# A change to a kernel

A Trainium2 kernel in Tile. Each change is traced through the code before it is run; then its result is given, and at the end why.

## The inputs

From the reference program:

~~~python
D_MODEL = 1024
BATCH = 1
SEQ = 1024
DEPTH = 2
GRID_W = 64
CTX_LEN = 256
N_MIXERS = 2
N_LRU_LAYERS = (DEPTH + 1) // 2
N_ATTN_LAYERS = DEPTH // 2
LRU_WIDTH = D_MODEL
LRU_BLOCKS = 8
LRU_BLOCK_W = LRU_WIDTH // LRU_BLOCKS
CONV_W = 4
LRU_C = 8.0
HEAD_DIM = 128
N_HEADS = D_MODEL // HEAD_DIM
N_KV_HEADS = 2
GROUP = N_HEADS // N_KV_HEADS
WINDOW = 128
QBLOCK = 128
QKV_WIDTH = (N_HEADS + 2 * N_KV_HEADS) * HEAD_DIM
ROPE_BASE = 10000.0
N_EXPERTS = 16
EXPERT_FF = 1024
CAPACITY_FACTOR = 2
NORM_EPS = 1e-6
NEG_INF = -1e30
kernel_name = "hybrid_rglru_swa_ecmoe_diffusion"
_drawn_inputs = setup_inputs
def setup_inputs(seed: int = 0) -> dict:
    key = jax.random.key(seed)
    ks = jax.random.split(key, 24)
    f32 = jnp.float32
    nrm = lambda k, shape, s: jax.random.normal(k, shape, f32) * s
    u = jax.random.uniform(ks[12], (N_LRU_LAYERS, 2, LRU_WIDTH), f32, minval=0.9, maxval=0.999)
    p = u ** (1.0 / LRU_C)
    lru_lambda = jnp.log(p) - jnp.log1p(-p)
    return {
        "x": nrm(ks[0], (BATCH, SEQ, D_MODEL), 1.0),
        "c": nrm(ks[1], (BATCH, D_MODEL), 1.0),
        "ctx": nrm(ks[2], (BATCH, CTX_LEN, D_MODEL), 1.0),
        "c_ctx": nrm(ks[3], (D_MODEL,), 1.0),
        "ada_w": nrm(ks[4], (DEPTH, D_MODEL, 6 * D_MODEL), 0.5 * D_MODEL ** -0.5),
        "ada_b": nrm(ks[5], (DEPTH, 6 * D_MODEL), 0.02),
        "norm1_g": 1.0 + nrm(ks[6], (DEPTH, D_MODEL), 0.02),
        "norm2_g": 1.0 + nrm(ks[7], (DEPTH, D_MODEL), 0.02),
        "lru_w_in": nrm(ks[8], (N_LRU_LAYERS, D_MODEL, 2 * LRU_WIDTH), D_MODEL ** -0.5),
        "lru_conv_w": nrm(ks[9], (N_LRU_LAYERS, CONV_W, LRU_WIDTH), CONV_W ** -0.5),
        "lru_conv_b": nrm(ks[10], (N_LRU_LAYERS, LRU_WIDTH), 0.02),
        "lru_gate_w": nrm(ks[11], (N_LRU_LAYERS, 2, LRU_BLOCKS, LRU_BLOCK_W, 2 * LRU_BLOCK_W), LRU_BLOCK_W ** -0.5),
        "lru_gate_b": nrm(ks[13], (N_LRU_LAYERS, 2, LRU_BLOCKS, 2 * LRU_BLOCK_W), 0.02),
        "lru_lambda": lru_lambda,
        "lru_w_out": nrm(ks[14], (N_LRU_LAYERS, LRU_WIDTH, D_MODEL), LRU_WIDTH ** -0.5),
        "attn_w_qkv": nrm(ks[15], (N_ATTN_LAYERS, D_MODEL, QKV_WIDTH), D_MODEL ** -0.5),
        "attn_sink": nrm(ks[16], (N_ATTN_LAYERS, N_HEADS), 0.5),
        "attn_w_o": nrm(ks[17], (N_ATTN_LAYERS, N_HEADS * HEAD_DIM, D_MODEL), (N_HEADS * HEAD_DIM) ** -0.5),
        "moe_router": nrm(ks[18], (DEPTH, D_MODEL, N_EXPERTS), D_MODEL ** -0.5),
        "moe_w_gate": nrm(ks[19], (DEPTH, N_EXPERTS, D_MODEL, EXPERT_FF), D_MODEL ** -0.5),
        "moe_w_up": nrm(ks[20], (DEPTH, N_EXPERTS, D_MODEL, EXPERT_FF), D_MODEL ** -0.5),
        "moe_w_down": nrm(ks[21], (DEPTH, N_EXPERTS, EXPERT_FF, D_MODEL), EXPERT_FF ** -0.5),
        "final_g": 1.0 + nrm(ks[22], (D_MODEL,), 0.02),
    }
def setup_inputs(seed=0):
    import zlib
    import numpy as np
    out = dict(_drawn_inputs(seed))
    spreads = {}
    factors = {'norm1_g': 4.123, 'norm2_g': 7.689, 'lru_gate_b': 8.0, 'attn_sink': 8.0, 'final_g': 2.856}
    for name, (base, spread) in spreads.items():
        noise = np.random.default_rng([zlib.crc32(name.encode()), seed]).standard_normal(out[name].shape)
        drawn = base * np.exp(spread * noise) if base else spread * noise
        out[name] = __import__('jax').numpy.asarray(drawn.astype(out[name].dtype))
    for name, factor in factors.items():
        out[name] = (out[name] * factor).astype(out[name].dtype)
    return out
~~~

## The kernel

This version passes the check below. Parts that the changes do not touch are left out, as marked.

~~~python
import math
from contextlib import ExitStack
import numpy as np
import concourse.bass as bass
import concourse.tile as tile
from concourse import mybir
from concourse._compat import with_exitstack
F32 = mybir.dt.float32
F32R = mybir.dt.float32r
BF16 = mybir.dt.bfloat16
I32 = mybir.dt.int32
AF = mybir.ActivationFunctionType
OP = mybir.AluOpType
# ... lines 14 to 16 left out
P = 128
D = 1024
KT = 8
SEQ = 1024
CTX = 256
NTOK = SEQ + CTX
NE = 16
# ... lines 24 to 29 left out
A_AT = (2, 3, 5)
X_AT = (3, 4, 5)
class Stream:
    def __init__(self, nc):
        self.nc = nc
        self.src = []
# ... lines 36 to 40 left out
    def add_pool(self, pool, bufs, upto=1 << 30, tag="raw"):
# ... lines 42 to 44 left out
    def fill(self, gate=None):
        while self.loaded < (self.limit or len(self.src)):
# ... lines 47 to 55 left out
            self.nc.sync.dma_start(t, self.src[i])
            self.tile[i] = t
            p[2].append(i)
            self.loaded += 1
    def borrow(self, key, dt=F32R):
        p = next(p for p in self.pools if len(p[2]) < p[1])
        p[2].append(key)
        return p[0].tile([P, 2048], dt, name=str(key), tag=p[4])
    def get(self, i):
        if i >= self.loaded:
            self.fill()
        return self.tile[i]
    def done(self, i):
        for p in self.pools:
            if i in p[2]:
                p[2].remove(i)
        self.done_n.add(i)
        self.fill()
class Ring:
    def __init__(self, *pools):
        self.pools, self.n = pools, {}
    def tile(self, shape, dt, name=None, tag=None, bufs=4):
        n = self.n[tag] = self.n.get(tag, -1) + 1
        k = n % 4 == 3
        return self.pools[k].tile(shape, dt, name=name, tag=tag, bufs=1 if k else 3)
class Parts:
    def __init__(self, tc, es, name, groups, **kw):
        self.of = {}
        for i, tags in enumerate(groups):
            pool = es.enter_context(tc.tile_pool(name=f"{name}{i}", bufs=1, **kw))
            for t in tags.split():
                self.of[t] = pool
        self.last = pool
    def tile(self, shape, dt, name=None, tag=None, **kw):
        return self.of.get(tag, self.last).tile(shape, dt, name=name, tag=tag or name, **kw)
@with_exitstack
def hybrid_kernel(ctx: ExitStack, tc: tile.TileContext, I, out, dbg=None, stop=None):
    nc = tc.nc
    dbg = dbg or {}
    PE, ACT, DVE, POOL = nc.tensor, nc.scalar, nc.vector, nc.gpsimd
# ... lines 96 to 98 left out
    HL = [dram.tile([SEQ, D], F32, name=f"hl{i}") for i in range(2)]
# ... lines 100 to 102 left out
    KD = dram.tile([CTX // P, P, 2, P], F32, name="kd")
    VD = dram.tile([NTOK // P, P, 256], F32, name="vd")
    QT = dram.tile([KT, P, NH, P], F32, name="qt")
    RT = {(l, u): dram.tile([2, D], F32, name=f"rt{l}_{u}") for l in range(2) for u in range(6)}
    cst = ctx.enter_context(tc.tile_pool(name="cst", bufs=1))
    def const(name, shape, dt=F32, src=None, pool=cst, q=None):
        t = pool.tile(shape, dt, name=name, tag=name)
        (q or POOL).dma_start(t, src if src is not None else I[name])
        return t
    st = Stream(nc)
    raw0 = ctx.enter_context(tc.tile_pool(name="raw0", bufs=4))
    st.add_pool(raw0, 4)
    ids = {}
    def plan(key, aps):
        ids[key] = ids.get(key, []) + list(range(len(st.src), len(st.src) + len(aps)))
        st.src.extend(aps)
    def plan_ada(l, u, upto=4):
        plan(("ada", l, u), [I["ada_w"][l, u, c] for c in range(len(ids.get(("ada", l, u), [])), upto)])
# ... lines 121 to 133 left out
    for b in range(L):
        for lu in LRU_FILL.get(b, []):
# ... lines 136 to 141 left out
    def moe_order():
        yield 0, 0
        yield 1, 0
        for e in range(NE):
            last = [(2, e), (1, e + 1)]
            if e + 1 < NE:
                yield 0, e + 1
            for m, x in last if e + 2 < NE else last[::-1]:
                if x < NE:
                    yield m, x
    def plan_moe(l):
        for m, e in moe_order():
            plan(("moe", l, e, m), [I["moe_w"][l, e, m, c] for c in range(4)])
    plan_moe(0)
    plan(("qkv",), [I["w_qkv"][c] for c in range(6)])
    plan(("wo", 1), [I["w_o"][c] for c in range(4)])
    plan(("z1",), [ZT[1][:, :, 0:2 * P].rearrange("b p t -> p b t")])
# ... lines 159 to 167 stand in the diff
            PE.matmul(o[:, a:b], h, wh[:, a:b], start=start, stop=False)
        for a, b in cuts:
            PE.matmul(o[:, a:b], h, wl[:, a:b], start=False, stop=False)
        for a, b in cuts:
            PE.matmul(o[:, a:b], l, wh[:, a:b], start=False, stop=stop)
    def std_of(pool, ss):
        r = pool.tile([P, 1], F32, name="rstd", tag="rstd", bufs=3)
        ACT.activation(r, ss, AF.Sqrt, scale=1.0 / D, bias=epst)
        return r
    def rstd_of(pool, ss):
# ... lines 178 to 180 left out
    def transpose4(pool, src, c0, tag):
        tp = pool.tile([P, 512], F32, name="tp", tag=tag, bufs=2)
        for q in range(4):
            PE.transpose(tp[:, q * P:(q + 1) * P], src[:, c0 + q * P:c0 + (q + 1) * P], ident)
        return tp
    def v4(t):
        return t.rearrange("p (a b) -> p a b", a=4)
    lcol = const("lcol", [P, NB, 11], q=nc.sync)
    st.limit = 1
# ... lines 190 to 192 left out
    st.limit = None
    st.fill()
    late_c = []
    def late(name, shape, dt=F32):
        t = cst.tile(shape, dt, name=name, tag=name)
        late_c.append((t, I[name]))
# ... lines 199 to 203 left out
    slots = {"l": late("slotl", [P, P, KT], BF16), "c": late("slotc", [P, P, 2], BF16)}
    quarter = late("quarter", [P, 1])
    scol = cst.tile([P, KT, 32], F32, name="scol")
    epst = cst.tile([P, 1], F32, name="epst")
    DVE.memset(epst, EPS)
    warm = cst.tile([P, 1], F32, name="warm")
    def ada_steps(l, u, psum, tag, bufs=2):
        ps = psum.tile([P, 512], F32, name=f"ada{l}_{u}", tag=tag, bufs=bufs)
        bias = ada_bias.pop((l, u), None)
        if bias is None:
            bias = cst.tile([P, 2, 256], F32, name="adab", tag="adab", bufs=1)
            ACT.dma_start(bias, I["ada_b"][l, u])
        for c, i in enumerate(ids[("ada", l, u)]):
            w = st.get(i)
            for q in range(2):
                kt = 2 * c + q
                for j in range(4):
                    PE.matmul(ps[32 * j:32 * j + 32, 0:256], scol[:, kt, :],
                              w[:, q * 1024 + j * 256:q * 1024 + (j + 1) * 256],
                              start=(kt == 0), stop=(kt == KT - 1))
            st.done(i)
# ... lines 225 to 229 left out
        if (l, u) not in ((0, 0), (0, 1)):
            for row in range(2):
                POOL.dma_start(RT[l, u][row].rearrange("(j n) -> j n", j=4), r[row:P:32])
# ... lines 233 to 236 left out
    def ada_unit(*a):
        for _ in ada_steps(*a):
            pass
        return ada_res[0]
    def load_row(pool, name, l, u, row, tag=None):
        t = pool.tile([P, D], F32, name=name, tag=tag or name)
        POOL.dma_start(t, RT[l, u][row].partition_broadcast(P))
        return t
    route_c = {}
    def route_load(l):
        rt = cst.tile([P, KT, 32], F32, name=f"router{l}", tag="router")
        POOL.dma_start(rt, I["router"][l])
        cols = cst.tile([P, 2, 2, KT], F32, name=f"rcol{l}", tag="rcol")
        for row in range(2 if l == 0 else 1):
            for k, u in ((0, 4), (1, 3)):
                POOL.dma_start(cols[:, row, k], RT[l, u][row].rearrange("(k p) -> p k", p=P))
# ... lines 253 to 255 left out
    xbp = es_x.enter_context(tc.tile_pool(name="xbp", bufs=1))
# ... lines 257 to 267 left out
    g1c = const("g1c", [P, KT], src=I["norm1_c"])
    identb = late("identb", [P, P], BF16)
    psX = lps.tile([P, 3, 512], F32, name="psx", tag="psx")
    psY = lps.tile([P, 3, 512], F32, name="psy", tag="psy")
    junk = xbp.tile([P, 2 * NTOK], BF16, name="junk", tag="xh")[:, 0:D]
# ... lines 273 to 275 left out
    def x_tile(i):
        return st.get(ids[("x", i // 2)][0])[:, (i % 2) * D:(i % 2 + 1) * D]
# ... lines 278 to 283 left out
        DVE.tensor_scalar(dg[i], ident, r, None, op0=OP.mult)
    def x_turn(i):
        for hh in range(2):
            tp = lps.tile([P, 512], F32, name="tp", tag="misc", bufs=2)
# ... lines 288 to 305 left out
    def proj(ps, w, kts, chunks=(0, 1, 2)):
        h, l = w
        for kt in kts:
# ... lines 309 to 319 left out
    def mod_cols(half):
        res = ada_res[0]
        tp = lps.tile([P, 512], F32, name="tpm", tag="misc", bufs=2)
# ... lines 323 to 325 left out
        k0 = half * 4
        g = g1c[:, k0:k0 + 4].rearrange("p (j s) -> p s j", s=2)
        for row in (1, 0):
# ... lines 329 to 331 left out
    def mod(kts, n):
        a, b = CH[n]
        row = 1 if n == 0 else 0
        kts = list(kts)
        for k, kt in enumerate(kts + [None, None]):
# ... lines 337 to 349 left out
        def tile(*_, **__):
            return psY[:, 2]
# ... lines 352 to 361 left out
        DVE.tensor_scalar(lt[1], lt[0], 2.0, None, op0=OP.add)
# ... lines 363 to 373 left out
        DVE.tensor_scalar(lt[3], lam, 0.0, 8.0, op0=OP.min, op1=OP.mult)
# ... lines 375 to 381 left out
    for _ in range(4):
# ... lines 383 to 396 left out
    for _ in lams:
# ... lines 398 to 400 left out
    for _ in ada:
# ... lines 402 to 456 left out
    def conv_high(b):
        s = state[b]
        s["xh"] = xbp.tile([P, NTOK], F32R, name="xh", tag="xh")
        s["xl"] = xbp.tile([P, NTOK], F32R, name="xl", tag="xl")
# ... lines 461 to 463 left out
        DVE.tensor_tensor(s["xl"], s["xc"][:, 0:N], s["xh"].bitcast(F32), OP.subtract)
# ... lines 465 to 542 left out
    for _ in ada02:
# ... lines 544 to 591 left out
    def out_setup(l, tiles, zpool, get_w, last=None):
        o = Out()
        o.l, o.tiles, o.get_w, o.zpool, o.last = l, tiles, get_w, zpool, last
# ... lines 595 to 598 left out
        o.ps = Parts(tc, o.es, f"pp{l}", ("acc0", "acc1", "acc2", "tp"), space=PSUM)
        o.zpool = zpool or p
        o.rows, o.logits, o.z, o.x, o.acc, o.h2, o.hT, o.part, o.stage = {}, {}, {}, {}, {}, {}, {}, {}, {}
        o.ra, o.rc, o.rstd, o.seen, o.wait, o.fill = {}, {}, {}, set(), [], None
        for kd in {t[0] for t in tiles}:
# ... lines 604 to 607 left out
    def out_rows(o, kd):
        row = 1 if kd == "c" else 0
        for nm, u in (("g1", 2), ("A", 4), ("B", 3)):
            o.rows[kd, nm] = load_row(o.p, f"row{kd}{nm}", o.l, u, row, tag=f"row{nm}")
    def out_router(o, kd):
        row = 1 if kd == "c" else 0
# ... lines 614 to 618 left out
        for kt in range(KT):
# ... lines 620 to 624 left out
        kd, i, c = o.tiles[n]
# ... lines 626 to 633 left out
        kd, i, c = o.tiles[n]
# ... lines 635 to 644 left out
    def out_prod(o, n, kts):
        kts = [kt for kt in kts if (n, kt) not in o.seen]
        o.seen.update((n, kt) for kt in kts)
# ... lines 648 to 651 left out
        for kt in kts:
            h, lo = (zh[:, kt], zl[:, kt]) if kt < o.nz[n] else [t[:, c:c + P] for t in o.last[kt]]
# ... lines 654 to 656 left out
        kd, i, c = o.tiles[n]
# ... lines 658 to 664 left out
        kd, i, c = o.tiles[n]
# ... lines 666 to 673 left out
    def out_route(o, n, stage):
# ... lines 675 to 677 left out
        kd, i, c = o.tiles[n]
# ... lines 679 to 696 left out
        else:
            lo = o.ps.tile([P, 512], F32, name="lo", tag="tp", bufs=2)
# ... lines 699 to 731 left out
    def out_last(o, fill):
        n = len(o.tiles) - 1
        kd, i, c = o.tiles[n]
        halves = [slice(0, 512), slice(512, D)]
# ... lines 736 to 745 left out
        tp = transpose4(o.ps, x, 0, "tp")
        ACT.activation(hT[:, 0:4], v4(tp), AF.Copy)
        tp = transpose4(o.ps, x, 512, "tp")
# ... lines 749 to 762 left out
        o.wait, o.fill = [lambda c=c: finish(c) for c in halves], fill
    def softmax(o, kd, t0, t1, aff=None):
# ... lines 765 to 777 left out
    def topk_steps(o, kd, T, cap):
        p, ps, logits = o.p, o.ps, o.logits[kd]
        Q = T * 16
        f = lambda nm, sh, dt=F32, bufs=1: p.tile(sh, dt, name=nm + kd, tag="tk" + nm, bufs=bufs)
        pst = lambda nm: ps.tile([P, 512], F32, name=nm, tag="tp", bufs=2)
        xp, cm = xperm, cmat
        aff = (o.aff if kd == "l" else softmax(o, kd, 0, T))[:, 0:T]
        wait = lambda: o.wait.pop(0)() if o.wait else None
        yield
        tp = pst("tka")
# ... lines 788 to 800 left out
        src = [aT[:, c] for c in parts]
# ... lines 802 to 853 left out
        DVE.tensor_scalar(gt, aT, thr, 0.0, op0=OP.is_gt, op1=OP.add, accum_out=cnt[:, 0:1])
        DVE.tensor_scalar(eq, aT, thr, 0.0, op0=OP.is_equal, op1=OP.add, accum_out=cnt[:, 1:2])
        DVE.tensor_copy(cnb[:, 0:2], cnt)
        es_ = f("es", [P, P])[0:Q]
        DVE.tensor_tensor_scan(es_, one, eq, 0.0, op0=OP.mult, op1=OP.add)
        yield
        tp = pst("tkc")
# ... lines 861 to 864 left out
        DVE.scalar_tensor_tensor(eq, es_, bud, eq, op0=OP.is_le, op1=OP.mult)
        DVE.tensor_tensor(gt, gt, eq, OP.add)
        DVE.tensor_tensor_scan(es_, one, gt, 0.0, op0=OP.mult, op1=OP.add)
        DVE.tensor_copy(cnb[:, 2:3], es_[:, P - 1:P])
        yield
        tp = pst("tkd")
        PE.matmul(tp[0:Q, 0:1], cm[0:Q, 1, 0:Q], cnb[:, 2:3], start=True, stop=True)
        DVE.tensor_copy(bud, tp[0:Q, 0:1])
        DVE.scalar_tensor_tensor(es_, es_, bud, gt, op0=OP.add, op1=OP.mult)
        yield
        tp = pst("tke")
# ... lines 876 to 882 left out
        for _ in topk_steps(o, "l", KT, 128):
# ... lines 884 to 887 left out
    def moe_split(l):
# ... lines 889 to 891 left out
        def upto(k):
            while todo and todo[-1][0] <= k:
                kk, (m, e, c) = todo.pop()
                i = ids[("moe", l, e, m)][c]
                w = st.get(i)
                pool, nb = (wspl, 4) if l == 0 else (wspA, 3)
                h = pool.tile([P, 2, D], F32R, name="wh", tag="wh", bufs=nb)
                lo = pool.tile([P, 2, D], F32R, name="wl", tag="wl", bufs=nb)
                split(h, lo, w.rearrange("p (a b) -> p a b", a=2))
                sp[kk] = (h, lo)
                if l == 1:
                    st.done(i)
        return {v: k for k, v in enumerate(order)}, sp, upto
    def moe(l, has_ctx, tail, rawx=None, ms=None):
        es2 = ExitStack()
        if l == 1:
            rawy1 = es2.enter_context(tc.tile_pool(name="rawy1", bufs=2))
            st.add_pool(rawy1, 2, ids[("moe", 1, NE - 1, 2)][-1] + 1)
            st.fill(lambda t: ACT.activation(t[:, 0:1], epst, AF.Copy))
        p = Parts(tc, es2, f"mp{l}", ("xgc yc sg a", "xgl ohc ah al yl", ""))
        ps = Parts(tc, es2, f"mps{l}", ("acc", "tp", "accc") if has_ctx else ("acc", "tp"), space=PSUM)
        early = rawx is not None
        if not early:
            rawx = es2.enter_context(tc.tile_pool(name="rawx0", bufs=RAWX[l]))
        kds = ["l", "c"] if has_ctx else ["l"]
        T = {"l": KT, "c": 2}
        oh, meta, xg, X, SG, Act = {}, {}, {}, {}, {}, {}
        rowsrc = {"l": HL[l], "c": HC.rearrange("n (j d) -> (n j) d", j=4)}
        rowdst = {"l": XR[l], "c": XC.rearrange("n (j d) -> (n j) d", j=2)}
        def meta_a(e):
            for kd in kds:
                pool, tag = (cst, "adab") if kd == "l" else (p, "ohc")
                o = pool.tile([P, P, T[kd]], BF16, name="oh" + kd, tag=tag, bufs=1)
                DVE.tensor_tensor(o, slots[kd], tk[kd][0][:, e][:, None, :].to_broadcast([P, P, T[kd]]), OP.is_equal)
                oh[kd, e] = o
        def meta_b(e):
            for kd in kds:
                pt = ps.tile([P, 512], F32, name="mt", tag="tp", bufs=2)
                o = oh[kd, e]
                for i in range(T[kd]):
                    PE.matmul(pt[:, 0:5], o[:, :, i], tk[kd][1][:, i, e], start=(i == 0), stop=(i == T[kd] - 1))
# ... lines 933 to 942 left out
                POOL.indirect_dma_start(out=t, out_offset=None, in_=rowsrc[kd],
# ... lines 944 to 951 left out
                meta[kd, e] = (ix, g)
        def to_stationary(src, nm, bufs):
            h = p.tile([P, KT, P], F32R, name=nm + "h", tag=nm + "h", bufs=bufs)
            lo = p.tile([P, KT, P], F32R, name=nm + "l", tag=nm + "l", bufs=bufs)
            def half(hh):
                tp = transpose4(ps, src, hh * 512, "tp")
                split(h[:, 4 * hh:4 * hh + 4], lo[:, 4 * hh:4 * hh + 4], v4(tp))
            return (h, lo), [lambda: half(0), lambda: half(1)]
        def to_stationary_c(src, nm, n):
            m, w = KT // n, 32 * n
            tp = ps.tile([P, 512], F32, name="tpc", tag="tp", bufs=2)
            for q in range(m):
                PE.transpose(tp[:, q * w:(q + 1) * w], src[:, q * P:(q + 1) * P], ident[0:w, 0:w])
            o = p.tile([P, m, w], F32, name=nm + "c", tag=nm + "c", bufs=2)
            ACT.activation(o, tp[:, 0:256].rearrange("p (a b) -> p a b", a=m), AF.Copy)
            return [o[:, kt % m, 32 * (kt // m):32 * (kt // m) + 32] for kt in range(KT)]
        def joined(t, accc):
            ACT.activation(t, accc[64:128], AF.Copy)
            DVE.tensor_tensor(t, t, accc[0:64], OP.add)
        def prep_x(e):
            X["l", e], steps = to_stationary(xg.pop(("l", e)), "x", 2)
            if has_ctx:
                def c_():
                    X["c", e] = to_stationary_c(xg.pop(("c", e)), "x", 4)
                steps.append(c_)
            return steps
        def prep_a(e, nm="a"):
            Act["l", e], steps = to_stationary(Act["l", e], nm, 1 if nm == "a" else 2)
            if has_ctx:
                def c_():
                    Act["c", e] = to_stationary_c(Act["c", e], "a", 2)
                steps.append(c_)
            return steps
        pos_in, sp, split_upto = ms or moe_split(l)
        AHEAD = 3 if l == 0 else 2
        def matrix(m, e, side, side_c, hooks, after_ctx=None):
            acc = ps.tile([P, D], F32, name="acc", tag="acc", bufs=2)
            accc = ps.tile([P, 512], F32, name="accc", tag="accc", bufs=2) if has_ctx else None
            k0 = pos_in[m, e, 0]
            def ctx_mm(c):
                i = ids[("moe", l, e, m)][c]
                w = st.get(i)
                for j in range(4):
                    r, n = j // 2, j % 2
                    PE.matmul(accc[32 * j:32 * j + 32], side_c[2 * c + r], w[:, r * D + n * 512:r * D + (n + 1) * 512],
                              start=c == 0, stop=c == 3)
                if not (after_ctx and c == 3):
                    st.done(i)
            dead = []
            if after_ctx:
                split_upto(k0 + AHEAD - 1)
                for c in range(4):
                    ctx_mm(c)
                after_ctx(accc)
            for kt in range(KT):
                k = k0 + kt // 2
                if kt % 2 == 0:
                    split_upto(k + AHEAD - (after_ctx is not None))
                    if after_ctx and kt == 2:
                        st.done(ids[("moe", l, e, m)][3])
                h, lo = sp[k]
                mm3(acc, side[0][:, kt], side[1][:, kt], h[:, kt % 2], lo[:, kt % 2], D, kt == 0, kt == KT - 1)
                if has_ctx and not after_ctx and kt % 2:
                    ctx_mm(kt // 2)
                if kt % 2:
                    dead.append(k)
                if kt == KT - 1:
                    for k2 in dead:
                        sp.pop(k2)
                for f in hooks.get(kt, ()):
                    f()
            return acc, accc
        def gate_mm(e, hooks):
            a, ac = matrix(0, e, X["l", e], X.get(("c", e)), hooks)
# ... lines 1026 to 1028 left out
            if has_ctx:
                sc_ = p.tile([64, 512], F32, name="sgc", tag="sgc", bufs=1)
                joined(sc_, ac)
                ACT.activation(sc_, sc_, AF.Silu)
                SG["c", e] = sc_
        def up_mm(e, hooks):
            u, uc = matrix(1, e, X.pop(("l", e)), X.pop(("c", e), None), hooks)
            a = p.tile([P, D], F32, name="a", tag="a", bufs=1)
            DVE.tensor_tensor(a, SG.pop(("l", e)), u, OP.mult)
            Act["l", e] = a
            if has_ctx:
                a = p.tile([64, 512], F32, name="acx", tag="acx", bufs=1)
                joined(a, uc)
                DVE.tensor_tensor(a, SG.pop(("c", e)), a, OP.mult)
                Act["c", e] = a
        def put(kd, e, src):
            row = g2row if kd == "l" else g2c
            t = p.tile([P, D] if kd == "l" else [64, 512], F32, name="y" + kd, tag="y" + kd,
                       bufs=2 if kd == "l" and l == 0 else 1)
            ix, g = meta.pop((kd, e))
            if kd == "c":
                joined(t, src)
                src = t
            DVE.scalar_tensor_tensor(t, src, g, row, op0=OP.mult, op1=OP.mult)
            POOL.indirect_dma_start(out=rowdst[kd], out_offset=bass.IndirectOffsetOnAxis(ap=ix[:, :1], axis=0), in_=t,
                                    in_offset=None, compute_op=OP.add)
        def down_mm(e, hooks, after_ctx=None, use=None):
            y, yc = matrix(2, e, Act.pop(("l", e)), Act.pop(("c", e), None), hooks, after_ctx)
            if use:
                return use(y)
            if has_ctx and not after_ctx:
                put("c", e, yc)
            put("l", e, y)
        run = lambda fs: [f() for f in fs]
        def place_at(at, fs):
            r = {}
            for k, f in zip(at, fs):
                r.setdefault(k, []).append(f)
# ... lines 1067 to 1070 left out
        split_upto(2 if early else 0)
        run(prep_x(0))
        if not early:
            st.add_pool(rawx, RAWX[l], ids[("moe", l, NE - 1, 2)][-1] + 1)
            st.fill(first_word)
        split_upto(1)
        meta_b(1)
        meta_a(2)
        g2row = load_row(p, "g2row", l, 5, 0)
        g2row1[0] = g2row
        if has_ctx:
            g2c = p.tile([64, 512], F32, name="g2c")
            for j in range(2):
                POOL.dma_start(g2c[32 * j:32 * j + 32], RT[l, 5][1, j * 512:(j + 1) * 512].partition_broadcast(32))
        gate_mm(0, {6: [lambda: meta_b(2)]})
        up_mm(0, place_at(X_AT, prep_x(1)))
        for e in range(NE - 1):
            if e == 4 and l == 0:
                arow["A"] = load_row(xap, "arA", 1, 1, 0)
                arow["B"] = load_row(xap, "arB", 1, 0, 0)
            hooks = place_at(A_AT, prep_a(e))
            if e + 3 < NE:
                hooks.setdefault(1, []).append(lambda: meta_a(e + 3))
                hooks.setdefault(6, []).append(lambda: meta_b(e + 3))
            if e + 2 == NE:
                t_end = tail(p, ps, down_mm, joined if has_ctx else None, meta, oh, (g2row, g2c) if has_ctx else None)
            gate_mm(e + 1, hooks)
            if e + 2 < NE:
                down_mm(e, {})
                up_mm(e + 1, place_at(X_AT, prep_x(e + 2)))
            else:
                up_mm(e + 1, {})
                down_mm(e, place_at(A_AT, prep_a(e + 1, "x")))
        t_end()
        es2.close()
        st.drop_pool(rawx)
    woH, woL = hH[:, :, 0:D], hL[:, :, 0:D]
    def wo_split0(c):
        i = ids[("wo", 0)][c]
        split(woH[:, 2 * c:2 * c + 2], woL[:, 2 * c:2 * c + 2], st.get(i).rearrange("p (a b) -> p a b", a=2))
        st.done(i)
    st.limit = None
# ... lines 1113 to 1125 left out
    split(z6h, z6l, z6[:, 0:CTX])
    chain_sq(L, 0)
    chain_sq(L, 1, "xc")
    def split2(n):
        z2 = [t[:, 0:L, D + (n - 2) * P:D + (n - 1) * P] for t in (hH, hL)]
        z, zr0[n] = zr0[n], z2
        ACT.activation(z2[0], z[:, 0:L], AF.Copy)
        return lambda: POOL.tensor_tensor(z2[1], z[:, 0:L], z2[0].bitcast(F32), OP.subtract)
    z7h = xbp.tile([P, NTOK], F32R, name="z7h", tag="xh")
    z7l = xbp.tile([P, NTOK], F32R, name="z7l", tag="xl")
    last = state.pop(L)
    cols = [slice(0, CTX), slice(CTX, N)]
    for c in cols:
        for d in range(2):
            ACT.activation(last["t", d][:, c], last["t", d][:, c], AF.Sqrt)
    for c in cols:
        f, y = last["t", 0], last["y"]
        for d in range(2):
            a, t, i = last["a", d], last["t", d], last["i", d]
            DVE.tensor_tensor(t[:, c], t[:, c], i[:, c], OP.mult)
            r = slice(None, None, -1 if d else 1)
            seed = 0.0 if c is cols[0] else i[:, 0:1] if d else i[:, CTX - 1:CTX]
# ... lines 1148 to 1150 left out
        split(z7h[:, c], z7l[:, c], y[:, c])
        if c is cols[0]:
# ... lines 1153 to 1156 left out
    st.done("y")
    if "zt" in dbg:
        POOL.dma_start(ZT[0][L], z7[:, 0:NTOK])
        POOL.dma_start(dbg["zt"], ZT[0])
# ... lines 1161 to 1165 left out
    i_x = ids[("xc",)][0]
    o0.x = {n: st.get(i_x)[:, n * D:(n + 1) * D] for n in range(2)}
# ... lines 1168 to 1184 left out
    for kt in range(L):
        out_prod(o0, 3, [kt])
        for n, stage in between.get(kt, ()):
# ... lines 1188 to 1192 left out
    def side0(n, kt):
        if n == 3 and kt == 0:
            st.done(i_x)
# ... lines 1196 to 1200 left out
    for _ in ctx_choice:
# ... lines 1202 to 1206 left out
    for nm, src in (("x1l", XR[0]), ("x1c", XC), ("h2l", HL[0]), ("h2c", HC)):
        if nm in dbg:
            POOL.dma_start(dbg[nm], src)
    if "posl" in dbg:
        for nm in ("l", "c"):
            t = moep.tile([P, KT if nm == "l" else 2, 16], F32, name="dbgp" + nm)
            DVE.tensor_copy(t, tk[nm][0].rearrange("p e t -> p t e"))
            POOL.dma_start(dbg["pos" + nm], t)
    if stop in (1, 2):
        return
    wspA = ctx.enter_context(tc.tile_pool(name="wspA", bufs=1))
# ... lines 1218 to 1229 stand in the diff
        ss = p.tile([P, 1], F32, name="ss", tag="ss", bufs=3)
        ACT.activation(junk, x, AF.Square, accum_out=ss)
        r = rstd_of(p, ss)
        DVE.scalar_tensor_tensor(x, x, r, rowA, op0=OP.mult, op1=OP.mult)
        DVE.tensor_tensor(x, x, rowB, OP.add)
    def qkv_prod(u, hl, c):
        for kt in range(KT):
            wh, wl = wq[c, kt // 4]
            mm3(u, hl[0][:, kt], hl[1][:, kt], wh[:, kt % 4], wl[:, kt % 4], 512, kt == 0, kt == KT - 1)
    def k_turn(ps, k):
        tp = ps.tile([P, 512], F32, name="tpk", tag="tp", bufs=2)
        for g in range(2):
            PE.transpose(tp[:, g * P:(g + 1) * P], k[:, g * P:(g + 1) * P], ident)
        return tp
    def k_store(p, ps, k, t):
        tp = k_turn(ps, k)
        kT = p.tile([P, 2, P], F32, name="kT", tag="xc", bufs=2)
        ACT.activation(kT, tp[:, 0:256].rearrange("p (a b) -> p a b", a=2), AF.Copy)
        POOL.dma_start(KD[t], kT)
    hx, hs, us, kq, arow = {}, {}, {}, {}, {}
    def a_load(n):
        hx[n] = xap.tile([P, D], F32, name="xa", tag="xa", bufs=2)
        POOL.dma_start(hx[n], XR[0][n * P:(n + 1) * P])
    def tail0(p, ps, down_mm, joined, meta, oh, rows):
        X, row, back_c = {}, {}, {}
        for k, u in (("A", 1), ("B", 0)):
            row[k] = p.tile([P, D], F32, name="cr" + k, tag="xgl", bufs=3)
            POOL.dma_start(row[k], RT[1, u][1].partition_broadcast(P))
        def back():
            back_c["y"] = p.tile([64, D], F32, name="y2", tag="ah")
            POOL.memset(back_c["y"], 0.0)
            for i, tag in enumerate(("sg", "xgl")):
                X[i] = p.tile([P, D], F32, name="xc1", tag=tag, bufs=3 if i else 1)
                POOL.dma_start(X[i], XC[i * P:(i + 1) * P])
            tp = ps.tile([P, 512], F32, name="to", tag="tp", bufs=2)
            for i in range(2):
                PE.matmul(tp[0:64, i * P:(i + 1) * P], oh["c", NE - 1][:, 0:64, i], identb, start=True, stop=True)
            back_c["oh"] = p.tile([64, 2, P], F32, name="ohT", tag="ac", bufs=2)
            ACT.activation(back_c["oh"], tp[0:64, 0:256].rearrange("p (a b) -> p a b", a=2), AF.Copy)
        def t_ctx(yc):
            t = p.tile([64, 512], F32, name="yc", tag="acx")
            joined(t, yc)
            g = meta.pop(("c", NE - 1))[1]
            for j in range(2):
                q = slice(32 * j, 32 * j + 32)
                DVE.scalar_tensor_tensor(back_c["y"][q, j * 512:(j + 1) * 512], t[q], g[q], rows[1][q], op0=OP.mult,
                                         op1=OP.mult)
            ACT.activation(warm, epst, AF.Sqrt)
        def add(i):
            for a in (0, 512):
                d = ps.tile([P, 512], F32, name="accc", tag="accc", bufs=2)
                PE.matmul(d, back_c["oh"][:, i], back_c["y"][:, a:a + 512], start=True, stop=True)
                DVE.tensor_tensor(X[i][:, a:a + 512], X[i][:, a:a + 512], d, OP.add)
        def norm(i):
            junk = p.tile([P, D], F32, name="junk", tag="a")
            ln(p, X[i], junk, row["A"], row["B"])
        def more(n):
            st.limit = ids[("qkv",)][n]
            st.fill(first_word)
        hl = []
        def turn(i):
            h = p.tile([P, KT, P], F32R, name="xh", tag="xh", bufs=2)
            lo = p.tile([P, KT, P], F32R, name="xl", tag="xl", bufs=2)
            for hh in range(2):
# ... lines 1294 to 1302 stand in the diff
            turn(1)
            for n in range(2):
                a_load(n)
            wq_split(1, wspl, 4)
            st.limit = ids[("wo", 1)][0]
            st.fill(first_word)
            for n in range(2):
                ln(p, hx[n], p.tile([P, D], F32, name="junk", tag="a"), arow["A"], arow["B"])
            us = []
            for i in range(2):
                u = ps.tile([P, 512], F32, name="ukv", tag="acc", bufs=2)
                qkv_prod(u, hl[i], 0)
                us.append(u)
                k = p.tile([P, 256], F32, name="kc", tag="xgc", bufs=3)
                ACT.activation(k, u[:, 0:256], AF.Copy)
                v = p.tile([P, 256], F32, name="vc", tag="ac", bufs=2)
                ACT.activation(v, u[:, 256:512], AF.Copy)
                POOL.dma_start(VD[i], v)
# ... lines 1321 to 1323 left out
        return t_end
    es_a = ExitStack()
    xap = es_a.enter_context(tc.tile_pool(name="xap", bufs=1))
    st.limit = ids[("qkv",)][1]
    moe(0, True, tail0)
    for nm, src in (("x2l", XR[0]), ("x2c", XC)):
        if nm in dbg:
            POOL.dma_start(dbg[nm], src)
# ... lines 1332 to 1339 left out
    ps = Parts(tc, es5, "pas", ("u0 u1", "u2", "tp"), space=PSUM)
# ... lines 1341 to 1343 left out
    def a_turn(n):
        h = p.tile([P, KT, P], F32R, name="hah", tag="hah", bufs=2)
        lo = p.tile([P, KT, P], F32R, name="hal", tag="hal", bufs=2)
        x = hx.pop(n)
        for hh in range(2):
            tp = transpose4(ps, x, hh * 512, "tp")
            split(h[:, 4 * hh:4 * hh + 4], lo[:, 4 * hh:4 * hh + 4], v4(tp))
        hs[n] = (h, lo)
# ... lines 1352 to 1355 left out
    def rope(dst, src, nh, cs):
        v = lambda a: a.rearrange("p (h d) -> p h d", d=HD)
        t = p.tile([P, 512], F32, name="rt", tag="rt", bufs=1)[:, 0:nh * HD]
        sw = src.rearrange("p (g s f) -> p g s f", s=2, f=32)[:, :, ::-1]
        sn = cs[:, 1].rearrange("p (r s f) -> p r s f", r=2, s=2)
        DVE.tensor_tensor(v(dst), v(src), cs[:, 0][:, None, :].to_broadcast([P, nh, HD]), OP.mult)
# ... lines 1362 to 1365 left out
    def a_kv(n):
        u0 = us.pop((n, 0))
        v = p.tile([P, 256], F32, name="vst", tag="vst", bufs=1)
        ACT.activation(v, u0[:, 256:512], AF.Copy)
        POOL.dma_start(VD[2 + n], v)
        k = p.tile([P, 256], F32, name="kro", tag="kro", bufs=1)
        cs = css.pop(n)
# ... lines 1373 to 1375 left out
    def a_q(n, c):
        k, q, cs = kq[n]
        rope(q[:, (c - 1) * 512:c * 512], us.pop((n, c)), 4, cs)
    def k_split(t, src):
        a = t * P
        split(kH[:, :, a:a + P], kL[:, :, a:a + P], src.rearrange("p (g t) -> p g t", g=2))
    def a_store(n):
        k, q, _ = kq.pop(n)
        k_split(2 + n, k_turn(ps, k)[:, 0:256])
        qt = p.tile([P, NH, P], F32, name="qt", tag="qt", bufs=1)
        for hh in range(2):
            tp = transpose4(ps, q, hh * 512, "tp")
            ACT.activation(qt[:, 4 * hh:4 * hh + 4], v4(tp), AF.Copy)
        POOL.dma_start(QT[n], qt)
    def kc_load():
        r = p.tile([P, 2, 256], F32, name="kr", tag="kr")
        POOL.dma_start(r, KD.rearrange("t p g k -> p t (g k)"))
        return r
    def wq2_split():
        for hf in range(2):
            i = ids[("qkv",)][4 + hf]
            w = st.get(i).rearrange("p (a b) -> p a b", a=4)
            h = p.tile([P, 4, 512], F32R, name=f"wqh2{hf}", tag="wh", bufs=2)
            lo = st.borrow(f"wql2{hf}").rearrange("p (a b) -> p a b", a=4)
            split(h, lo, w)
            wq[2, hf] = (h, lo)
        st.limit = None
        for hf in range(2):
            st.done(ids[("qkv",)][4 + hf])
    qs, qr, vr = {}, {}, {}
    def q_load(n):
        qr[n] = xap.tile([P, NH, P], F32, name="qr", tag="xa", bufs=2)
        POOL.dma_start(qr[n], QT[n])
    def q_split(n, g):
        if g == 0:
            t = wspl.tile([P, 2, NH, P], F32R, name="qhl", tag="wh", bufs=4)
            qs[n] = (t[:, 0], t[:, 1])
        c = slice(4 * g, 4 * g + 4)
        split(qs[n][0][:, c], qs[n][1][:, c], qr[n][:, c])
    def v_load(t0, n):
        r = wspl.tile([P, 8, 256], F32, name="vr", tag="wl", bufs=4)
        POOL.dma_start(r[:, 0:n], VD[t0:t0 + n].rearrange("t p d -> p t d"))
# ... lines 1418 to 1454 left out
    for hf in range(2):
# ... lines 1456 to 1465 left out
    ps = Parts(tc, es6, "pbs", ("s", "tp", "po"), space=PSUM)
# ... lines 1467 to 1530 left out
        tp = ps.tile([P, 512], F32, name="tp", tag="tp", bufs=2)
# ... lines 1532 to 1534 left out
    def split_p(n, g, k):
        tp = PTs[n, g, k]
        h = p.tile([P, 512], F32R, name="pth", tag="pth", bufs=3)
        lo = p.tile([P, 512], F32R, name="ptl", tag="ptl", bufs=3)
        split(h, lo, tp)
        PTs[n, g, k] = (h, lo)
    def av(n, g, k):
# ... lines 1542 to 1545 left out
        ph, pl = PTs.pop((n, g, k))
        t, c = kts[k], slice(g * P, (g + 1) * P)
        last = k == len(kts) - 1
        PE.matmul(o, vH[:, t, c], ph, start=k == 0, stop=False)
        PE.matmul(o, vL[:, t, c], ph, start=False, stop=False)
        PE.matmul(o, vH[:, t, c], pl, start=False, stop=last)
    def out_o(n, g):
        ot = v4(otw[:, g * 512:(g + 1) * 512])
        ACT.activation(ot, v4(po.pop((n, g))), AF.Copy)
        POOL.dma_start(ZT[1][4 * g:4 * g + 4, :, n * P:(n + 1) * P].rearrange("b p t -> p b t"), ot)
    wo1 = {}
    def wo_split1(c, k):
        i = ids[("wo", 1)][c]
        if k == 0:
            wo1[c] = [wspl.tile([P, 2, D], F32R, name=f"w{a}", tag=f"w{a}", bufs=4) for a in "hl"]
        split(wo1[c][0][:, k], wo1[c][1][:, k], st.get(i)[:, k * D:(k + 1) * D])
        if k:
            st.done(i)
# ... lines 1564 to 1573 left out
    def multiply(upto):
        while len(pend) > upto:
            job = pend.pop(0)
# ... lines 1577 to 1579 left out
    for i in range(len(heads) + 8):
        js = jobs.get(i, [])
# ... lines 1582 to 1591 left out
        if js:
            pend.append(js[0])
        multiply(1)
        for job in js[1:]:
            turn_p(*job)
            split_p(*job)
            pend.append(job)
# ... lines 1599 to 1617 left out
    if "zt1" in dbg:
        POOL.dma_start(dbg["zt1"], ZT[1])
# ... lines 1620 to 1626 left out
    i_z = ids[("z1",)][0]
    z1 = st.get(i_z).rearrange("p (b t) -> p b t", b=NB)
    o1.z = {n: z1[:, :, n * P:(n + 1) * P] for n in range(2)}
    ada5 = ada_steps(1, 5, o1.ps, "acc2", 1)
    for _ in range(3):
        next(ada5)
    st.limit = ids[("moe", 1, 0, 0)][0]
# ... lines 1634 to 1637 left out
    def side1(n, kt):
        if n == 0 and kt == 3:
            out_router(o1, "l")
            st.done(i_z)
# ... lines 1642 to 1644 left out
        if n == 1 and kt == 1:
            st.add_pool(rawx1, RAWX[1], ids[("moe", 1, NE - 1, 2)][-1] + 1)
        if 1 <= n <= 5 and kt in (1, 5):
            st.limit += 1
            st.fill(first_word)
            if n == 5:
                st.limit = ids[("fin",)][0]
        if n == KT - 1 and kt in (1, 3):
            ms1[2](kt // 2)
        if n == KT - 1 and kt == 7:
            for t in ("wh", "wl"):
                st.add_pool(wspB, 1, ids[("moe", 1, NE - 1, 2)][-1] + 1, t)
            st.fill(first_word)
    out_run(o1, 0, side1)
    out_last(o1, iter(()))
    topk_run(o1)
    o1.es.close()
    def tail1(p, ps, down_mm, _, meta, oh, __):
        return lambda: tail1_end(p, ps, down_mm, meta, oh)
    def tail1_end(p, ps, down_mm, meta, oh):
        e = NE - 1
        st.limit = None
        st.fill(first_word)
        fg = p.tile([P, D], F32, name="fg", tag="sg")
        ACT.dma_start(fg, I["final_g"].partition_broadcast(P))
        o, g = oh["l", e], meta["l", e][1]
        ohT = p.tile([P, KT, P], F32R, name="ohT", tag="ah")
        for hh in range(2):
            tp = ps.tile([P, 512], F32, name="to", tag="tp", bufs=2)
            for q in range(4):
                PE.matmul(tp[:, q * P:(q + 1) * P], o[:, :, 4 * hh + q], identb, start=True, stop=True)
            ACT.activation(ohT[:, 4 * hh:4 * hh + 4], v4(tp), AF.Copy)
        yh = p.tile([P, D], F32R, name="yh", tag="al")
        yl = p.tile([P, D], F32R, name="ylo", tag="xl", bufs=2)
        t = p.tile([P, D], F32, name="yl", tag="yl", bufs=1)
        def use(y):
            for c in (slice(0, 512), slice(512, D)):
                DVE.scalar_tensor_tensor(t[:, c], y[:, c], g, g2row1[0][:, c], op0=OP.mult, op1=OP.mult)
            for c in (slice(0, 512), slice(512, D)):
                split(yh[:, c], yl[:, c], t[:, c])
        down_mm(e, {}, None, use)
        ACT.activation(warm, epst, AF.Sqrt)
        xs, r = {}, {}
        def norm_a(i):
            x = st.get(ids[("fin",)][i // 2])[:, (i % 2) * D:(i % 2 + 1) * D]
            odd = i % 2 == 1
            if odd:
                xs[i] = ps.tile([P, D], F32, name="acc", tag="acc", bufs=2)
                d = [xs[i][:, 0:512], xs[i][:, 512:D]]
                for a in range(2):
                    PE.matmul(d[a], ident, x[:, a * 512:(a + 1) * 512], start=True, stop=False)
            else:
                xs[i] = x
                d = [ps.tile([P, 512], F32, name="tp", tag="tp", bufs=2) for _ in range(2)]
            for w, f in ((yh, True), (yl, False)):
                for a in range(2):
                    PE.matmul(d[a], ohT[:, i], w[:, a * 512:(a + 1) * 512], start=f and not odd, stop=not f)
            if not odd:
                for a in range(2):
                    c = slice(a * 512, (a + 1) * 512)
# ... lines 1705 to 1719 left out
    moe(1, False, tail1, rawx1, ms1)
def host_arrays(inp):
# ... lines 1722 to 1728 left out
    A["identb"] = np.eye(P).astype(bf)
# ... lines 1730 to 1753 left out
    rows = lambda w: w.reshape(4, 2, P, D).transpose(0, 2, 1, 3).reshape(4, P, 2048)
    A["w_out"] = rows(f(inp["lru_w_out"])[0])
    A["w_o"] = rows(f(inp["attn_w_o"])[0])
# ... lines 1757 to 1762 left out
    mw = np.empty((2, NE, 3, 4, P, 2, D), np.float32)
    for m, k in enumerate(("moe_w_gate", "moe_w_up", "moe_w_down")):
        mw[:, :, m] = f(inp[k]).reshape(2, NE, 4, 2, P, D).transpose(0, 1, 2, 4, 3, 5)
    A["moe_w"] = mw.reshape(2, NE, 3, 4, P, 2048)
# ... lines 1767 to 1774 left out
    same = (q[:, None] % 16) == (q[None, :] % 16)
# ... lines 1776 to 1810 left out
~~~

## The check

Each version is built for the chip and then run in the instruction-level simulator with its race detector on. The run must end, and the outputs must be finite and agree with the reference within bounds. A version can fail by a data race, a semaphore race, a deadlock, NaN or inf, wrong values, a read of memory that it has not written, or a refusal by the build. The simulator fills memory that was never written with NaN and refuses most reads of bytes that still belong to an earlier tile. Tile gives a tile its slot at its first write; tiles of one tag take their slots in the order in which the code first writes them, while other ready work may be reordered; a deadlock over slots is found when the kernel is built.

## Change 1, to the kernel above

~~~diff
--- before.py
+++ after.py
@@ -159,9 +159,9 @@
     plan_ada(1, 5)
     plan_moe(1)
     plan(("fin",), [XR[1][c * 2 * P:(c + 1) * 2 * P].rearrange("(t p) d -> p t d", p=P) for c in range(4)])
-    def split(h, l, src):
+    def split(h, l, src, low=DVE):
         ACT.activation(h, src, AF.Copy)
-        DVE.tensor_tensor(l, src, h.bitcast(F32), OP.subtract)
+        low.tensor_tensor(l, src, h.bitcast(F32), OP.subtract)
     def mm3(o, h, l, wh, wl, n, start, stop):
         cuts = [(a, min(a + 512, n)) for a in range(0, n, 512)]
         for a, b in cuts:
@@ -1218,12 +1218,12 @@
     wspB = ctx.enter_context(tc.tile_pool(name="wspB", bufs=1))
     wspl = Ring(wspA, wspB)
     wq = {}
-    def wq_split(c, pool, nb, halves=(0, 1)):
+    def wq_split(c, pool, nb, halves=(0, 1), low=DVE):
         for hf in halves:
             i = ids[("qkv",)][2 * c + hf]
             h = pool.tile([P, 4, 512], F32R, name=f"wqh{c}{hf}", tag="wh", bufs=nb)
             lo = pool.tile([P, 4, 512], F32R, name=f"wql{c}{hf}", tag="wl", bufs=nb)
-            split(h, lo, st.get(i).rearrange("p (a b) -> p a b", a=4))
+            split(h, lo, st.get(i).rearrange("p (a b) -> p a b", a=4), low)
             st.done(i)
             wq[c, hf] = (h, lo)
     def ln(p, x, junk, rowA, rowB):
@@ -1294,9 +1294,9 @@
                 tp = transpose4(ps, X[i], hh * 512, "tp")
                 split(h[:, 4 * hh:4 * hh + 4], lo[:, 4 * hh:4 * hh + 4], v4(tp))
             hl.append((h, lo))
-        wq_ = lambda hf: wq_split(0, wspl, 4, (hf,))
-        hooks = {1: [lambda: add(0)], 2: [lambda: more(4), lambda: add(1)], 3: [lambda: norm(0), lambda: wq_(0)],
-                 5: [lambda: turn(0)], 6: [lambda: norm(1)], 7: [lambda: wq_(1)]}
+        hooks = {1: [lambda: add(0), lambda: wq_split(0, wspl, 4, (0,))],
+                 2: [lambda: more(4), lambda: add(1), lambda: norm(0)],
+                 4: [lambda: norm(1), lambda: wq_split(0, wspl, 4, (1,), POOL)], 6: [lambda: turn(0)]}
         def t_end():
             back()
             down_mm(NE - 1, hooks, t_ctx)
~~~

### Trace

**Step 1. Hunks.**
- `split` gains `low=DVE`, and the low-half subtract runs on `low`. The default leaves every other caller as it was.
- `wq_split` gains `low` and passes it on. It touches tags `wh` and `wl`, the `wq` dictionary and the raw slots of the stream.
- `tail0` drops the lambda `wq_` and rewrites `hooks`. `wq_split(0, wspl, 4, (0,))` moves from kt 3 to kt 1. `norm(0)` moves from 3 to 2, `norm(1)` from 6 to 4 and `turn(0)` from 5 to 6. The second half moves from 7 to 4, with its low part on POOL. The buffers include the four `wspl` slots per tag, `X`, tags `a`, `xh`, `xl`, and PSUM tags `tp` and `accc`.

**Step 2. The POOL operand.** Is `POOL.tensor_tensor(lo, src, h.bitcast(F32), OP.subtract)` legal? `lo` and `h` come from `wspl` and `src` from a stream slot; all are SBUF pools, since none carries `space=PSUM`. The Trainium skill's PSUM page bars GpSimd from PSUM only. `split2` has the same form: `POOL.tensor_tensor(z2[1], z[:, 0:L], z2[0].bitcast(F32), OP.subtract)`, with an F32R output. The ACT write of `h` before it is a cross-engine dependency that Tile tracks through the tile. Shapes are [P, 4, 512] on all three. This operand is legal.

**Step 3. Names and order of the norm chain.** `add(0)` at kt 1 writes `X[0]`, `norm(0)` at kt 2 follows it, `add(1)` at kt 2 writes `X[1]`, and `norm(1)` comes at kt 4. `turn(0)` at kt 6 reads the normed `X[0]`, and `turn(1)` follows in `t_end`. `add` needs `back_c["y"]`: its latent-side memset stands in `back()`, and its values are written in `t_ctx`, called through `after_ctx(accc)` before the kt loop. `hl` still receives tile 0 before tile 1. Every read follows its writer.

**Step 4. The raw stream at kt 1.** Does `st.get(ids[("qkv",)][0])` find a loaded tile? `st.limit = ids[("qkv",)][1]` is set before `moe(0, ...)`, so index qkv[0] may load and qkv[1] may not. In the last matrix, `ctx_mm(0)` to `ctx_mm(2)` each call `st.done(i)`, which frees raw slots and fills; only block 3 is held until kt 2. So qkv[0] has a slot without block 3 being done. The second half needs qkv[1]; `more(4)` at kt 2 raises the limit before its read at kt 4. The stream serves both reads.

**Step 5. Ring indices.** `Ring.tile` counts per tag: `n = self.n.get(tag, -1) + 1`, `k = n % 4 == 3`, and `pools[k]`. Indices 0, 1, 2 modulo 4 go to `wspA` with 3 buffers; index 3 modulo 4 goes to `wspB` with one. The question is which index each `wh` tile receives now.

Layer 0 splits 16·3·4 = 192 blocks, indices 0 to 191, if `order` follows `moe_order` (the line building it is left out, but `pos_in` numbers it). By `moe_order`, e = 14 yields (0,15), then the reversed pair (1,15), (2,14); e = 15 yields (2,15). This agrees with the calls: gate 15, up 15, down 14, then down 15 in `t_end`. Thus down 15 has k0 = 188, and down 14 has 184.

- First trip, block 0: index 0, `wspA`. Block 3: `wspB`.
- Down 14, kt 6: `split_upto(187 + 3)` creates 188, 189 and 190.
- Down 15, prelude: `split_upto(188 + 3 - 1)` = 190, nothing new.
- kt 0: `split_upto(k + AHEAD - (after_ctx is not None))` = 190, nothing new.
- kt 1: no `split_upto` call, since kt is odd; the hook runs.
- kt 2: `split_upto(189 + 3 - 1)` = 191, the last block.

Before the change, the last block took ring index 191 at kt 2, and wq[0,0] took 192 at kt 3. Now the hook at kt 1 runs first. wq[0,0] takes 191, hence the single `wspB` slot. The last block takes 192 in `wspA`, in the slot of 188, whose readers at kt 0 and 1 are already written. That part is sound. wq[0,1] at kt 4 takes 193, in the slot of 189, read at kt 2 and 3: also sound.

**Step 6. The next two tiles.** `t_end` calls `wq_split(1, wspl, 4)` after `turn(1)`. wq[1,0] takes 194, `wspA`, the slot of 190, last read at kt 5. wq[1,1] takes 195; 195 % 4 = 3, so it takes `wspB` with `bufs=1`. Its predecessor there is index 191, which is now wq[0,0]. Formerly it was the last expert block, dead after kt 7, and the four qkv halves sat in 192 to 195, four distinct slots.

The slot is therefore still needed. `qkv_prod(u, hl[i], 0)` is written after `wq_split(1, ...)` and reads `wq[0, kt // 4]`, so wq[0,0] has later readers in `t_end`. The same arithmetic holds for tag `wl`.

**Step 7. Can reordering rescue it?** The context products depend on `hl`, wq[0,0], wq[0,1] and PSUM, not on wq[1,1]. If those were the only readers, ready matmuls could run ahead and free the slot. So `t_end` alone does not prove a cycle.

The later phase decides. `a_kv` pops `us.pop((n, 0))` and takes v from `u0[:, 256:512]`: chunk 0 is the k/v chunk of each latent tile n too, and `us.pop((n, c))` in `a_q` shows chunks 1 and 2 are produced per tile. The calling lines (1418 to 1454 region) are left out, yet `qkv_prod` takes its weights from `wq[c, ...]` and no printed line rewrites `wq[0, 0]`.

So wq[0,0] must live until the last latent tile n = 7. wq[1,1] is needed for chunk 1 of n = 0. Chunk 1 of n = 0 reads `hs[0]`; `a_turn` allots `hah` with `bufs=2`, so n = 2 cannot write its `hah` until tile 0's readers end. Hence: the write of wq[1,1] waits for chunk 0 of n = 7; that waits for `hah` of tiles 2, 4 and so on; those wait for chunk 1 of n = 0; that waits for wq[1,1]. The cycle closes, whichever ready work is moved.

**Step 8. Remaining place.** The unused slot is the one with index 192, dead after kt 7, but index 196 is the next to reach it; nothing diverts 195 there, because the choice is `n % 4`.

**Step 9. Weighing.** The POOL subtract, the stream and the norm order hold. The early hook exchanges ring indices 191 and 192 between wq[0,0] and the last expert block, putting two live weight halves on one `wspB` buffer. Since Tile guards slots, the forecast is a slot deadlock found at the build rather than stale data. The remaining doubt lies in the unseen latent calls.

Verdict before the run: it deadlocks (chance of passing: 4 in 100).

### Result

The version deadlocked.

~~~text
DeadlockException: Deadlock detected!
Tile wqh11_10559 (needed by I-10561, InstActivation from kernel.py::163) is waiting for a slot of tag 'wh' of pool 'wspB' (bufs=1); all of that tag's slots are held by wqh00_10435.
If the tiles on a line above must be live at the same time, raise bufs= for their tag or give some of them another tag.
  line 1807, in kernel: with tile.TileContext(nc) as tc:
~~~

## Trying a fix

Steps 5 to 7 found this fault: `wqh11` takes ring index 195, the one `wspB` buffer of `wh`, while `wqh00` holds it from index 191. The kt 1 hook must follow the `split_upto` at kt 2, so that the last expert block takes 191.

~~~diff
--- before.py
+++ after.py
@@ -1295,6 +1295,6 @@
                 split(h[:, 4 * hh:4 * hh + 4], lo[:, 4 * hh:4 * hh + 4], v4(tp))
             hl.append((h, lo))
-        hooks = {1: [lambda: add(0), lambda: wq_split(0, wspl, 4, (0,))],
-                 2: [lambda: more(4), lambda: add(1), lambda: norm(0)],
+        hooks = {1: [lambda: add(0)],
+                 2: [lambda: wq_split(0, wspl, 4, (0,)), lambda: more(4), lambda: add(1), lambda: norm(0)],
                  4: [lambda: norm(1), lambda: wq_split(0, wspl, 4, (1,), POOL)], 6: [lambda: turn(0)]}
         def t_end():
~~~

At kt 2 the last block is split before the hooks run, so it takes 191 and the four halves take 192 to 195, in four distinct slots whose earlier readers are already written. Tag `wl` follows the same count. The split stays ahead of its old place at kt 3, and the POOL subtract and new norm order remain. A second fault in those moves, hidden by the deadlock, is the small remaining risk. Chance of passing: 93 in 100.

The patched version passed the check.

The patched version passed, so the halves no longer conflict; it was not run on a chip. The patch cures the fault for the check and adds no wait of its own. It gives up one kt of the early placement. The try's "must follow the `split_upto` at kt 2" is too strong: `split_upto(k0 + AHEAD)` ahead of the kt loop would also split block 191 first and leave the hook at kt 1.

## Why change 1 failed

The rule is that of `Ring.tile`: a tile's pool follows from its count within its tag, so the order of the calls decides which tiles share the one `wspB` buffer. Two tiles four counts apart, at `n % 4 == 3`, must not both be live.

Before the change the first hook that takes a ring tile stood at kt 3, after the last expert split at kt 2. The tile in `wspB` was then an expert block, dead after kt 7. The rule comes from the ring's code and the message.

On a chip. The build stops while the instructions are being ordered, so no program exists and nothing reaches a chip.

The trace in hindsight. The forecast was right, and steps 5 and 6 decided it. Step 5 has one false count, "creates 188, 189 and 190" at kt 6 of down 14: there kt 2 reaches 185 + 3 = 188, kt 4 reaches 189, and kt 6 adds only 190; the conclusion stands. Step 3 calls the memset "latent-side", but `back_c["y"]` takes the context rows. Step 7's cycle rests on left-out calls of `qkv_prod`; the two results settle that the shared slot was the fault, not each link of that chain. Step 4 rests on the left-out body of `fill`. The pass of the patched version agrees with steps 2 to 4, whose moves it keeps, apart from the first half's split, now at kt 2.

To carry over. When a call that allocates from a counted ring moves, earlier or later, past another allocation of the same tag, recount every tile's index from that point and check which tiles that must be live together now share too few buffers, above all the ring's single-buffer slot.
